# A change to a kernel

A Trainium2 kernel in raw Bass. Each change is traced through the code before it is run; then its result is given, and at the end why.

## The inputs

From the reference program:

~~~python
D_MODEL = 1024
BATCH = 1
SEQ = 256
DEPTH = 2
N_A_LAYERS = DEPTH // 2
N_B_LAYERS = DEPTH - N_A_LAYERS
RMS_EPS = 1e-6
RET_HEADS = 4
RET_QK_DIM = D_MODEL // RET_HEADS
RET_V_DIM = 2 * D_MODEL // RET_HEADS
RET_CHUNK = 128
RET_IN = 2 * RET_HEADS * RET_QK_DIM + 2 * RET_HEADS * RET_V_DIM
FFN_HIDDEN = ((8 * D_MODEL + 3 * 256 - 1) // (3 * 256)) * 256
NSA_HEADS = 16
NSA_GROUPS = 4
NSA_REP = NSA_HEADS // NSA_GROUPS
NSA_HEAD_DIM = 64
CMP_LEN = 32
CMP_STRIDE = 16
CMP_HIDDEN = 256
SEL_LEN = 64
SEL_TOPK = 16
WINDOW = 512
Q_BLOCK = 128
NSA_IN = NSA_HEADS * NSA_HEAD_DIM + 3 * NSA_HEADS
KV_SHARED_OUT = 6 * NSA_GROUPS * NSA_HEAD_DIM
REL_BUCKETS = 32
REL_MAX_DIST = 128
DEPTH_2 = 1
CTX_LEN = 256
GRID_W = 64
EPS = 1e-6
CHUNK = 128
A_GROUPS = 8
A_WIDTH = 1024
A_GROUP_DIM = A_WIDTH // A_GROUPS
N_HEADS = 16
N_KV_HEADS = 4
HEAD_DIM = 64
B_WIDTH = N_HEADS * HEAD_DIM
KV_WIDTH = N_KV_HEADS * HEAD_DIM
WINDOW_2 = 128
BLOCK = 128
ROPE_BASE = 10000.0
OFF_U = 0
def setup_inputs(seed=0):
    out = dict(first_inputs(seed))
    for name, value in second_inputs(seed + 1).items():
        if name != "x":
            out[name + "_2"] = value
    return out
def setup_inputs(seed=0):
    import zlib
    import numpy as np
    out = dict(_drawn_inputs(seed))
    spreads = {}
    factors = {'ctx_2': 8.0,
     'c_ctx_2': 8.0,
     'b_ada_2': 8.0,
     'norm1_g_2': 8.0,
     'b_merge_gate_2': 8.0,
     'gmlp_ln_g_2': 8.0,
     'gmlp_ln_b_2': 8.0,
     'b_spatial_2': 8.0,
     'attn_sink_2': 8.0,
     'w_proj_b_2': 5.398,
     'norm2_g_2': 8.0,
     'w_router_2': 3.566,
     'w_exp_gate_2': 3.777,
     'w_exp_up_2': 3.515,
     'w_exp_down_2': 3.51}
    for name, (base, spread) in spreads.items():
        noise = np.random.default_rng([zlib.crc32(name.encode()), seed]).standard_normal(out[name].shape)
        drawn = base * np.exp(spread * noise) if base else spread * noise
        out[name] = __import__('jax').numpy.asarray(drawn.astype(out[name].dtype))
    for name, factor in factors.items():
        out[name] = (out[name] * factor).astype(out[name].dtype)
    return out
~~~

## The kernel

This version passes the check below. Parts that the changes do not touch are left out, as marked.

~~~python
from contextlib import ExitStack
import numpy as np
import concourse.bass as bass
from concourse import mybir
F32 = mybir.dt.float32
F32R = mybir.dt.float32r
ALU = mybir.AluOpType
ACT = mybir.ActivationFunctionType
AX_X = mybir.AxisListType.X
P = 128
D = 1024
T = 256
DC = D // P
# ... lines 14 to 18 left out
PAIRS = HID // 256
# ... lines 20 to 35 left out
UNIT = 2048
RING = 6
EUNIT = 4096
# ... lines 39 to 59 left out
U_RET = 0
# ... lines 61 to 69 left out
U_IN2 = U_F1 + 3 * PAIRS
U_PA = U_IN2 + IN2 // 256
U_PB = U_PA + 4
# ... lines 73 to 79 stand in the diff
_at = 0
for _name, _n in [("mix_pre0", 8), ("mix_pre1", 8), ("mix_post0", 8), ("mix_post1", 8), ("ffn_pre0", 8),
                  ("ffn_pre1", 8), ("ffn_post0", 8), ("ffn_post1", 8), ("kv_norm", 8), ("norm1", 8),
# ... lines 83 to 100 left out
X_RET, X_RO, X_F0, X_H0, X_KV, X_NQ, X_NO, X_F1, X_H1, X_IN2 = 0, 8, 16, 24, 25, 33, 41, 45, 53, 54
# ... lines 102 to 106 left out
TURN_BANKS = {N_POST0: (0, 1, 2, 3), N_POSTF0: (0, 1, 2, 3), N_POST1: (4, 5, 6, 7), N_POSTF1: (4, 5, 6, 7)}
ADDED = {N_PRE0: (0,), N_PREF0: (0,), N_PRE1: (0,), N_PREF1: (0,), N_IN2: (0, 3)}
RS_NO = {N_PRE0: 0, N_PREF0: 1, N_PRE1: 2, N_PREF1: 3, N_IN2: 4}
POST_NO = {N_POST0: 0, N_POSTF0: 1, N_POST1: 2, N_POSTF1: 3}
ROOT_NO = {n: n + sum(p < n for p in POST_NO) for n in range(N_MOE + 1)}
KV_BANKS = (4, 7, 5, 3, 5, 7)
IN2_BANKS = ((2, 3), (5, 6))
CBIAS_BANK = (6, 5)
FIRST_IN, BTAB_IN, REST_IN = 16, 3 * 16, 3 * 16
LN_END = 6
# ... lines 117 to 123 stand in the diff
        def sb(name, shape, dtype=F32):
            return ctx.enter_context(nc.sbuf_tensor(name, shape, dtype))
        def sem(name):
# ... lines 127 to 130 left out
        with nc.sbuf_tensor("hidden_split", [P, 2, 2, T], F32R) as f_split:
            pass
        final_gain = sb("final_gain", [P, D])
        with nc.sbuf_tensor("split_operands", [P, 3, EUNIT], F32R) as split_mem:
            pass
        late_and_tokens = sb("late_expert_slots_and_tokens", [P, 3 * EUNIT + 3 * DC * T])
# ... lines 137 to 140 left out
        x_hi = x_raw[:, 0:DC * T].rearrange("p (k t) -> p k t", k=DC)
        x_lo = x_raw[:, DC * T:2 * DC * T].rearrange("p (k t) -> p k t", k=DC)
        ada_rows = ring_tail[:, UNIT:UNIT + 512]
        cbias = ring_tail[:, UNIT + 512:UNIT + 1024].rearrange("p (h t n) -> p h t n", h=HEADS, t=2)
        vw_tok = ring_tail[:, UNIT + 1024:2 * UNIT].rearrange("p (k t) -> p k t", k=4)
# ... lines 146 to 150 left out
        cs = sb("cond_silu", [P, DC, 32])
# ... lines 152 to 154 left out
        gain = sb("mod_gain", [P, 3, DC])
        rs_tok = sb("inv_root_by_token", [P, 4])
        early = ring_tail[:, UNIT + 1024:2 * UNIT]
        w_gate = early[:, 0:384].rearrange("p (k n) -> p k n", k=DC)
# ... lines 159 to 161 left out
        smalls = sb("small_weights", [P, 2 * HD + DC * EXPERTS])
        w2v = smalls[:, 0:2 * HD].rearrange("p (c d) -> p c d", c=2)
        w_router = smalls[:, 2 * HD:].rearrange("p (k e) -> p k e", k=DC)
        gates = sb("nsa_gates", [P, HEADS, 6])
        moe_c = sb("router_constants", [P, 64])
        sink = sb("sink", [P, HEADS])
# ... lines 168 to 173 stand in the diff
        bias_dram = nc.dram_tensor("bias_skew", (HEADS, P, 384), F32).ap()
        def at(kb, *dims):
            n = int(np.prod(dims))
            o = int(kb * 256)
            assert o + n <= ARENA, (kb, dims)
# ... lines 179 to 209 left out
        o_n = at(24, DC, T)
# ... lines 211 to 214 left out
        q_n = at(0, DC, T)
# ... lines 216 to 221 left out
        cst = spare[:, 800:896].rearrange("p (i n) -> p i n", i=6)
        ada_slots = [ring_tail[:, 0:UNIT], sq.rearrange("p k t -> p (k t)"), at(32, UNIT), at(40, UNIT)]
# ... lines 224 to 229 stand in the diff
        ctx_rs = at(45, T)
        o_w = at(0, DC, T)
        va = at(8, 2, D)
        ln_g = at(16, D)
        ln_b = at(20, D)
        ga = at(8, DC, T)
        gb = at(16, DC, T)
# ... lines 237 to 240 left out
        ya = at(32, DC, T)
        q_w = at(40, DC, T)
        kd2 = at(48, GROUPS, 2, T)
        kw_raw = at(56, 2, 512)
# ... lines 245 to 271 left out
        used = sem("dense_used")
        hi_ready = sem("weights_hi_ready")
        lo_ready = sem("weights_lo_ready")
        xhi_ready = sem("tokens_hi_ready")
        xlo_ready = sem("tokens_lo_ready")
# ... lines 277 to 308 left out
        ctx_act = sem("ctx_act")
        ctx_mm = sem("ctx_mm")
# ... lines 311 to 314 left out
        ctx_ready = sem("ctx_ready")
# ... lines 316 to 318 left out
        kc_ev = sem("kc_ev")
# ... lines 320 to 364 left out
        va_ev = sem("va_ev")
# ... lines 366 to 370 left out
        qw_ev = sem("qw_ev")
# ... lines 372 to 374 left out
        vw_ev = sem("vw_ev")
# ... lines 376 to 416 left out
        def slot8(U):
            return ring[U % RING].rearrange("p (k n) -> p k n", k=8)
        def slot4(U):
            return ring[U % RING].rearrange("p (k n) -> p k n", k=4)
        def half_src(w, n0, half):
            return w.rearrange("(k p) n -> p k n", p=P)[:, 4 * half:4 * half + 4, n0:n0 + 512]
# ... lines 423 to 426 left out
        def xe_place(j):
            part, k = divmod(j, 8)
            bank = ((6, 6, 7, 7, 5, 5, 6, 6), (6, 6, 7, 7, 6, 6, 7, 7))[part][k]
# ... lines 430 to 433 left out
        def parts_of(U):
            b = SPLIT_NO[U] % 2
            return [w[:, b, :].rearrange("p (k n) -> p k n", k=8) for w in (w_hi, w_lo)]
        @block.sync
        def _(sp):
            def load(U, src, k, round_=0):
                dst = {8: slot8, 4: slot4, 2: slot2}[k](U) if k else ring[U % RING]
                V = U - RING
                if V in WHOLE:
                    sp.wait_ge(used, V + 1 + round_ * 6)
                elif V >= 0:
                    sp.wait_ge(lo_ready, 2 * SPLIT_NO[V] + 2 + round_ * 12)
                sp.dma_start(dst, src).then_inc(landed[U % RING], 16)
# ... lines 447 to 450 left out
            for half in range(2):
                k = slice(4 * half, 4 * half + 4)
                sp.dma_start(h[:, k, :], a["x_rows"].rearrange("p (k t) -> p k t", k=DC)[:, k, :]).then_inc(x_in[half], 16)
                sp.dma_start(slot8(U_RET)[:, k, :], first[:, k, :]).then_inc((half_landed, landed[0])[half], 16)
# ... lines 455 to 461 left out
            def load_ada(n):
# ... lines 463 to 465 left out
                elif n == 8:
                    sp.wait_ge(xhi_ready, X_RO + 8)
                    sp.wait_ge(xlo_ready, X_RO + 8)
# ... lines 469 to 489 left out
            for u, c in enumerate((0, 1, 2, 4, 3, 5)):
                load(U_KV + u, col_src(a["kv_w"], 256 * c), 8)
            for u in range(2):
                for kind, w in enumerate(("cmp_w1_k", "cmp_w1_v")):
                    load(U_W1 + 2 * u + kind, a[w].rearrange("(c p) n -> p c n", p=P)[:, 8 * u:8 * u + 8, :], 8)
            for u in range(4):
                load(U_NQ + u, col_src(a["nsa_w_in"], 256 * u), 8)
            for half in range(2):
                for k in range(4 * half, 4 * half + 4):
                    load(ADA_UNITS[k], ada_v[:, k, 0:UNIT], 0)
                for u in range(2 * half, 2 * half + 2):
                    load(NO_UNITS[u], row_src(a["nsa_w_out"], u), 2)
            for u in range(5):
                load(U_F1 + u, a["ffn_units1"][u], 0)
            with sp.Fori(0, (PAIRS - 3) // 2) as i:
                for u in range(5, 11):
                    unit = a["ffn_units1"][bass.ds(i * 6 + u, 1)]
                    load(U_F1 + u, unit.rearrange("u p n -> p (u n)"), 0, i)
# ... lines 508 to 515 stand in the diff
                for u in range(4):
                    load(U0 + u, row_src(a[w], u), 2)
                if U0 == U_PB:
# ... lines 519 to 523 left out
                    sp.wait_ge(xlo_ready, X_PA + 4)
                    load_expert(1)
            sp.wait_ge(lo_ready, 2 * SPLIT_NO[U_PB + 3] + 2)
# ... lines 527 to 529 left out
            for g, U in ((5, U_WO + 1), (3, U_WO + 3)):
                sp.wait_ge(lo_ready, 2 * SPLIT_NO[U] + 2)
                load_expert(g)
            sp.wait_ge(used, U_END - 1)
            load_expert(7)
            sp.wait_ge(used, U_END)
# ... lines 536 to 546 left out
        def taken(eng, U, r=0):
            eng.wait_ge(used, r * 6 + (U + 1) if not isinstance(r, int) else U + 1)
        def split_hi(act, U, r=0):
            n = SPLIT_NO[U]
            act.wait_ge(landed[U % RING], r * (96 // RING) + 16 * (U // RING + 1))
            if n >= 2:
                taken(act, SPLIT_UNITS[n - 2], r)
            for q in range(2):
                c = slice(q * UNIT // 2, (q + 1) * UNIT // 2)
                act.activation(w_hi[:, n % 2, c], ring[U % RING][:, c], ACT.Copy).then_inc(hi_ready, 1)
        def split_lo(dve, U, r=0):
            n = SPLIT_NO[U]
            for q in range(2):
                c = slice(q * UNIT // 2, (q + 1) * UNIT // 2)
                dve.wait_ge(hi_ready, r * 12 + (2 * n + q + 1))
                dve.tensor_tensor(w_lo[:, n % 2, c], ring[U % RING][:, c], w_hi[:, n % 2, c],
                                  ALU.subtract).then_inc(lo_ready, 1)
        JOINTS = {N_POST0: U_F0 + 1, N_POSTF0: U_KV + 1, N_POST1: U_F1 + 1, N_POSTF1: U_IN2 + 1}
        def quarter_hi_split(act, U, i):
            c = slice(i * UNIT // 4, (i + 1) * UNIT // 4)
            act.activation(w_hi[:, SPLIT_NO[U] % 2, c], ring[U % RING][:, c],
                           ACT.Copy).then_inc((quarter_hi, hi_ready)[i % 2], 1)
        def quarter_lo_split(dve, n, i):
# ... lines 570 to 573 left out
            elif i:
                dve.wait_ge(quarter_hi, list(JOINTS).index(n) + 1)
            ins = dve.tensor_tensor(w_lo[:, s % 2, c], ring[U % RING][:, c], w_hi[:, s % 2, c], ALU.subtract)
            if i % 2:
                ins.then_inc(lo_ready, 1)
        def pair_hi(act, u, src):
            act.activation(x_hi[:, 2 * (u % 4):2 * (u % 4) + 2, :], src, ACT.Copy).then_inc(xhi_ready, 1)
        def pair_lo(dve, x0, u, src):
            dve.wait_ge(xhi_ready, x0 + u + 1)
            c = slice(2 * (u % 4), 2 * (u % 4) + 2)
            dve.tensor_tensor(x_lo[:, c, :], src, x_hi[:, c, :], ALU.subtract).then_inc(xlo_ready, 1)
        def two_chunks(v, u):
            return v[:, 2 * u:2 * u + 2, :]
        def split_tokens_hi(act, src, ready):
            for k in range(DC):
                act.wait_ge(xn_ready, ready + k + 1)
                act.activation(x_hi[:, k, :], src[:, k, :], ACT.Copy).then_inc(xhi_ready, 1)
        def token_lo(dve, x0, src, k):
            dve.wait_ge(xhi_ready, x0 + k + 1)
            dve.tensor_tensor(x_lo[:, k, :], src[:, k, :], x_hi[:, k, :], ALU.subtract).then_inc(xlo_ready, 1)
# ... lines 594 to 621 left out
        def _(pe):
            def take(U, r=0):
                pe.wait_ge(landed[U % RING], r * (96 // RING) + 16 * (U // RING + 1))
# ... lines 625 to 639 left out
            def col_products(U, bank, place, r=0, x0=None):
                n = SPLIT_NO[U]
                hi, lo = parts_of(U)
                for b in range(2):
                    for k in range(8):
                        if b == 0 and k % 4 == 0:
                            pe.wait_ge(lo_ready, r * 12 + (2 * n + k // 4 + 1))
                        if b == 0 and x0 is not None:
                            pe.wait_ge(xlo_ready, x0 + k + 1)
# ... lines 649 to 652 left out
                mm.then_inc(used, 1)
            def col_T(U, bank, r=0, x0=None):
                col_products(U, bank, lambda b, w, x: (w[:, b * P:b * P + P], x), r, x0)
            def col_tok(U, bank, x0=None):
                col_products(U, bank, lambda b, w, x: (x[:, b * P:b * P + P], w), 0, x0)
            def pair_products(U, banks, place, x0, n):
                def chunk(v, k):
                    hi, lo = parts_of(U + v)
                    if k % 4 == 0:
                        pe.wait_ge(lo_ready, 2 * SPLIT_NO[U + v] + k // 4 + 1)
                    for b in range(2):
                        for i, (w, x) in enumerate(((hi, x_hi), (hi, x_lo), (lo, x_hi))):
                            left, right = place(b, w[:, k, :], x[:, k, :])
                            mm = pe.matmul(ps[:, banks[v], b * T:b * T + T], left, right,
                                           start=k == 0 and i == 0 and b == 0, stop=k == 7 and i == 2,
                                           skip_group_check=True)
                    return mm
                for k in range(6):
                    pe.wait_ge(xlo_ready, x0 + k + 1)
                    chunk(0, k)
                    chunk(1, k)
                for k in range(6, 8):
                    pe.wait_ge(xlo_ready, x0 + k + 1)
                    mm = chunk(0, k)
                mm.then_inc(used, 1)
                for k in range(6, 8):
                    mm = chunk(1, k)
                mm.then_inc(used, 1)
# ... lines 681 to 683 left out
            def wide_tok(U, banks, half, x0=None):
                n = SPLIT_NO[U]
                hi, lo = [w[:, n % 2, :].rearrange("p (k n) -> p k n", k=4) for w in (w_hi, w_lo)]
                for k, t in ((k, t) for k in range(4) for t in range(2)):
                    if t == 0 and k % 2 == 0:
                        pe.wait_ge(lo_ready, 2 * n + k // 2 + 1)
                    if t == 0 and x0 is not None:
                        pe.wait_ge(xlo_ready, x0 + 4 * half + k + 1)
                    for i, (x, w) in enumerate(((x_hi, hi), (x_hi, lo), (x_lo, hi))):
                        mm = pe.matmul(ps[:, banks[t], :], x[:, 4 * half + k, t * P:t * P + P], w[:, k, :],
                                       start=half == 0 and k == 0 and i == 0, stop=half == 1 and k == 3 and i == 2)
                mm.then_inc(used, 1)
            def row_T(U, x, banks, first, last, r=0, free=None):
                n = SPLIT_NO[U]
                hi, lo = [w.rearrange("p k n -> p (k n)").rearrange("p (c n) -> p c n", c=2) for w in parts_of(U)]
                pe.wait_ge(lo_ready, r * 12 + (2 * n + 2))
# ... lines 700 to 709 left out
                mm.then_inc(used, 1)
            def row_tok(U, x, banks, first, last, r=0, free=None):
                n = SPLIT_NO[U]
                hi, lo = [w.rearrange("p k n -> p (k n)").rearrange("p (c n) -> p c n", c=2) for w in parts_of(U)]
                pe.wait_ge(lo_ready, r * 12 + (2 * n + 2))
                for b in range(4):
# ... lines 716 to 718 left out
                    for c in range(2):
                        for i, (v, w) in enumerate(((x[0], hi), (x[0], lo), (x[1], hi))):
                            mm = pe.matmul(ps[:, banks[b], :], v[:, c, t * P:t * P + P], w[:, c, 512 * half:512 * half + 512],
                                           start=first and c == 0 and i == 0, stop=last and c == 1 and i == 2,
                                           skip_group_check=True)
# ... lines 724 to 754 left out
            hi, lo = parts_of(U_RET)
            for k in range(8):
# ... lines 757 to 759 left out
                for b in range(2):
                    for i, (w, x) in enumerate(((hi, x_hi), (hi, x_lo), (lo, x_hi))):
                        mm = pe.matmul(ps[:, 5, b * T:b * T + T], w[:, k, b::2], x[:, k, :],
                                       start=k == 0 and i == 0 and b == 0, stop=k == 7 and i == 2,
                                       skip_group_check=True)
# ... lines 765 to 815 left out
            for hd in range(RET_HEADS):
# ... lines 817 to 821 left out
                for e in range(4):
                    o = ps[:, 2 + e // 2, (e % 2) * T:(e % 2) * T + T]
                    c0 = hd * RET_V + e * P
                    pe.matmul(o, v_r[:, 0, c0:c0 + P], sT[:, hd % 2, 0:T], start=e % 2 == 0, stop=False,
                              skip_group_check=True)
                    mm = pe.matmul(o[:, P:T], v_r[:, 1, c0:c0 + P], sT[:, hd % 2, T:T + P], start=False, stop=True,
                                   skip_group_check=True)
# ... lines 829 to 904 left out
            for w in range(2):
                for kind in range(2):
                    take(U_W1 + 2 * w + kind)
                for c in range(8):
                    for kind in range(2):
# ... lines 910 to 912 left out
                        if c == 7:
                            mm.then_inc(used, 1)
            def half_unit(U, bank, b):
                hi, lo = parts_of(U)
                if b == 0:
                    pe.wait_ge(lo_ready, 2 * SPLIT_NO[U] + 2)
# ... lines 919 to 922 left out
                if b:
                    mm.then_inc(used, 1)
# ... lines 925 to 952 left out
            pe.wait_ge(ctx_act, 2)
# ... lines 954 to 988 left out
            def n_values(p):
# ... lines 990 to 998 left out
                for br in range(2):
                    for odd, o, d, g in outs:
                        pe.matmul(o, v_n[:, br, 0, d], n_pT[(2 * p + odd) % 4][:, br, 0:T], start=br == 0, stop=False,
                                  skip_group_check=True)
                    for odd, o, d, g in outs:
                        pe.matmul(o[:, P:T], v_n[:, br, 1, d], n_pT[(2 * p + odd) % 4][:, br, T:T + P], start=False, stop=False,
                                  skip_group_check=True)
                rows = slice(32 * (p % 4), 32 * (p % 4) + 32)
                pe.matmul(ps[:, 6, 0:T], vc[rows, p // 4, :], n_pc[rows, p // 4, :], start=False, stop=True,
                          skip_group_check=True).then_inc(s_pv, 2)
# ... lines 1009 to 1070 left out
            mm.then_inc(ctx_mm, 1)
            turn_rows(N_POST1, 1)
            pe.wait_ge(wr_set, 2)
            pe.matmul(ps[:, 1, 0:EXPERTS], ones[:], wr_sum, start=True, stop=False, skip_group_check=True)
            by_half = gs2.rearrange("p (i m c) -> p c i m", i=2, c=2)
            for b in range(2):
                for half in range(2):
                    pe.matmul(ps[64 * half:64 * half + 64, 1, 16 + 8 * b:24 + 8 * b], ident[:, b::2],
# ... lines 1079 to 1111 stand in the diff
                for c in range(2):
                    mm = pe.matmul(ps[:, 6, c * T:c * T + T], tab("perm"), src[:, c * T:c * T + T],
                                   start=True, stop=True)
                mm.then_inc(qp_mm, 1)
            for u in range(4):
                if u:
                    pe.wait_ge(*((ua_ev, u - 1) if u >= 2 else (qw_ev, 1)))
# ... lines 1119 to 1125 stand in the diff
                        for t in range(2):
                            mm = pe.matmul(ps[:, g // 2, (g % 2) * T + t * P:(g % 2) * T + t * P + P],
                                           va[:, t, g * P:g * P + P], ws[:, g, :], start=True, stop=True)
                        if g % 2:
                            mm.then_inc(sp_mm, 1)
            for u in range(4):
                pe.wait_ge(*((qw_ev, u) if u >= 2 else (ua_ev, 3 + u)))
                col_T(U_Q + u, 5 + 2 * (u % 2))
                if u:
                    turn_pairs(u, q_w[:, 2 * u - 2:2 * u, :].rearrange("p a t -> p (a t)"))
            def gate_half(u, b):
                n = SPLIT_NO[U_G + u]
                hi, lo = parts_of(U_G + u)
                if b == 0:
                    pe.wait_ge(*((gt_ev, u) if u else (qw_ev, 5)))
                    pe.wait_ge(lo_ready, 2 * n + 2)
                for k in range(8):
                    for i, (w, x) in enumerate(((hi, x_hi), (hi, x_lo), (lo, x_hi))):
                        mm = pe.matmul(ps[:, 7, b * T:b * T + T], w[:, k, b * P:b * P + P], x[:, k, :],
                                       start=k == 0 and i == 0, stop=k == 7 and i == 2)
                if b:
                    mm.then_inc(used, 1)
# ... lines 1148 to 1178 left out
            pe.wait_ge(vw_ev, 2)
# ... lines 1180 to 1196 left out
            for u in range(4):
                pe.wait_ge(xlo_ready, X_PA + u + 1)
# ... lines 1199 to 1204 left out
            def lg_partial(ks):
                for k in ks:
                    pe.wait_ge(x2_done, k // 2 + 1)
                    j = 32 * (k % 4)
                    mm = pe.matmul(ps[j:j + 32, 5, 0:T], wr_gained[:, k, :], h[:, k, :], start=k < 4, stop=k >= 4,
                                   skip_group_check=True)
                return mm
            def ss_partial(ks):
                for k in ks:
                    pe.wait_ge(sq_ready, 4 * N_MOE + k // 2 + 1)
                    j = 32 * (k % 4)
                    mm = pe.matmul(ps[j:j + 32, 4, 0:T], ones[:, 0:32], sq[:, k, :], start=k < 4, stop=k >= 4,
                                   skip_group_check=True)
# ... lines 1218 to 1256 left out
            pe.matmul(ps[:, 4, 0:2 * EXPERTS], tab("tri"), e_small[:, 1, 0:2 * EXPERTS], start=True, stop=False,
                      skip_group_check=True)
            pe.matmul(ps[:, 4, EXPERTS:2 * EXPERTS], ones[:], m[0], start=False, stop=True,
                      skip_group_check=True).then_inc(r_pos, 1)
# ... lines 1261 to 1352 left out
        def _(act):
# ... lines 1354 to 1367 left out
            def tokens_hi(posted, name, U):
                for k in range(DC):
                    act.wait_ge(h_ready, POST[posted] + k + 1)
                    act.activation(x_hi[:, k, :], h[:, k, :], ACT.Copy, scale=col(name, k)).then_inc(xhi_ready, 1)
# ... lines 1372 to 1380 left out
            for half in range(2):
                act.wait_ge(x_in[half], 16)
                for k in range(4 * half, 4 * half + 4):
                    act.activation(x_hi[:, k, :], h[:, k, :], ACT.Copy, scale=col("mix_pre0", k)).then_inc(xhi_ready, 1)
                act.wait_ge((half_landed, landed[0])[half], 16)
                c = slice(half * UNIT // 2, (half + 1) * UNIT // 2)
                act.activation(w_hi[:, 0, c], ring[0][:, c], ACT.Copy).then_inc(hi_ready, 1)
# ... lines 1388 to 1393 left out
            def ada_rows_out(i, bank):
# ... lines 1395 to 1398 left out
                act.activation(ada_rows, ps[:, bank, :], ACT.Copy).then_inc(ada_ev, 1)
# ... lines 1400 to 1451 left out
            def post(n, last, U):
# ... lines 1453 to 1470 left out
                act.activation(post_rows(3), rows, ACT.Copy, scale=pst[:, 9:10]).then_inc(y_copied, 1)
                for i in (1, 2):
                    quarter_hi_split(act, U + 1, i)
            def cbias_out(t):
                act.activation(cbias[:, :, t, 0:N_CMP], ps[:, CBIAS_BANK[t], 0:N_CMP * HEADS].rearrange("p (n h) -> p h n", n=N_CMP),
                               ACT.Copy).then_inc(cbias_ev, 1)
# ... lines 1477 to 1479 left out
            act.activation(bias_rows, ps[0:HEADS, 5, 0:384], ACT.Copy).then_inc(brow_ev, 1)
            cbias_out(0)
            def ffn(f, n, between=None):
# ... lines 1483 to 1486 left out
                def hidden_hi(j, r=0):
# ... lines 1488 to 1490 left out
                    act.activation(f_hi, hidden_of(j), ACT.Copy).then_inc(fhi_ready, 1)
                def silu_and_split(j, r=0):
                    split_hi(act, out_unit(f, j - 1), r)
                    silu(j, r)
                    split_hi(act, gate_unit(f, j + 1), r)
                    split_hi(act, gate_unit(f, j + 1) + 1, r)
                    hidden_hi(j, r)
                split_hi(act, gate_unit(f, 1))
                if f:
                    act.wait_ge(ctx_mm, 1)
                    act.activation(ctx_rt, ps[:, 0, 0:T], ACT.Sqrt, scale=1.0 / D, bias=EPS).then_inc(ctx_act, 1)
                roots(n)
                split_hi(act, gate_unit(f, 1) + 1)
# ... lines 1504 to 1507 left out
                    between()
                with act.Fori(0, (PAIRS - 3) // 2) as i:
# ... lines 1510 to 1515 stand in the diff
                pair_hi(act, 0, hidden_of(10))
            ffn(0, N_PREF0)
# ... lines 1518 to 1521 left out
            split_hi(act, U_KV + 2)
# ... lines 1523 to 1526 left out
            split_hi(act, U_KV + 3)
            split_hi(act, U_KV + 4)
# ... lines 1529 to 1562 left out
            for kind in range(2):
                rows = slice(64 * kind, 64 * kind + 60)
                taken(act, U_W1 + 2 + kind)
                act.activation(cmp_hid[rows, 0:T], ps[rows, kind, 0:T], ACT.Silu).then_inc(ctx_act, 1)
# ... lines 1567 to 1581 left out
            def n_pout(hd):
# ... lines 1583 to 1585 left out
                act.activation(n_pT[hd % 4], ps[:, 4:6, 0:384], ACT.Copy).then_inc(s_trev, 1)
# ... lines 1587 to 1590 left out
            def cmp_pout(b):
                act.wait_ge(cc_pe, 2 * b + 2)
                act.activation(n_pc[:, b, :], cmp_place(b), ACT.Copy).then_inc(cc_act, 1)
# ... lines 1594 to 1639 left out
            act.dma_start(ctxn, a["ctxT"].rearrange("(k p) t -> p k t", p=P)).then_inc(ctx_in, 16)
# ... lines 1641 to 1645 left out
            for q in range(2):
                ins = act.activation(ctx_sq[:, 4 * q:4 * q + 4, :], ctxn[:, 4 * q:4 * q + 4, :], ACT.Square)
            ins.then_inc(ctx_act, 1)
# ... lines 1649 to 1656 left out
            post(N_POSTF1, U_IN2 - 1, U_IN2)
            quarter_hi_split(act, U_IN2 + 1, 3)
            squares(N_IN2, of_h, lambda q: (h_ready, POST[N_POSTF1] + 2 * q + 2))
            act.wait_ge(ctx_mm, 2)
# ... lines 1661 to 1692 stand in the diff
                    for half in range(2):
                        for odd in range(2):
                            hp, op = slice(64 * half, 64 * half + 64), slice(64 * odd, 64 * odd + 64)
                            for s in range(2):
                                act.dma_start(kd2[hp, odd::2, s, :],
                                              kw_raw[op, s, :].rearrange("p (g t) -> p g t", g=2)).then_inc(kd_in, 16)
            for u in range(4):
                taken(act, U_Q + u)
                act.activation(q_w[:, 2 * u:2 * u + 2, :].rearrange("p a t -> p (a t)"), ps[:, 5 + 2 * (u % 2), :],
                               ACT.Copy, scale=HD ** -0.5).then_inc(qw_ev, 1)
                split_hi(act, U_Q + 2 + u)
            def gate_out(u):
                taken(act, U_G + u)
                act.activation((ga if u < 4 else gb)[:, 2 * (u % 4):2 * (u % 4) + 2, :],
                               ps[:, 7, :].rearrange("p (c t) -> p c t", c=2), ACT.Copy).then_inc(gt_ev, 1)
# ... lines 1708 to 1720 left out
            def w_pout(hd):
# ... lines 1722 to 1725 left out
                act.activation(w_pT(hd), ps[:, 4:6, :].rearrange("p b (k t) -> p (b k) t", k=2),
                               ACT.Copy).then_inc(s_trev, 1)
# ... lines 1728 to 1745 left out
            act.activation(w_pT(15)[:, 2:4, :], ps[:, 1, :].rearrange("p (k t) -> p k t", k=2), ACT.Copy).then_inc(s_trev, 1)
# ... lines 1747 to 1772 left out
            act.activation(ss_part, ps[:, 4, 0:T], ACT.Copy).then_inc(ssp_ev, 1)
            act.wait_ge(fold_mm, 1)
            act.activation(st[:, 1, 0:2], ps[:, 7, 0:4:2], ACT.Sqrt, scale=1.0 / D, bias=EPS).then_inc(root_ready, 1)
# ... lines 1776 to 1786 left out
            def expert(e):
# ... lines 1788 to 1795 left out
                act.activation(e_pT, ps[:, 7, 0:T], ACT.Copy).then_inc(ep_ev, 1)
# ... lines 1797 to 1808 left out
        def _(dve):
# ... lines 1810 to 1842 left out
            def gained_lo(x0, name, k):
                dve.wait_ge(xhi_ready, x0 + k + 1)
                dve.scalar_tensor_tensor(out=x_lo[:, k, :], in0=h[:, k, :], scalar=col(name, k), in1=x_hi[:, k, :],
                                         op0=ALU.mult, op1=ALU.subtract).then_inc(xlo_ready, 1)
# ... lines 1847 to 1882 left out
            for half in range(2):
# ... lines 1884 to 1888 left out
                dve.tensor_tensor(w_lo[:, 0, c], ring[0][:, c], w_hi[:, 0, c], ALU.subtract).then_inc(lo_ready, 1)
# ... lines 1890 to 2036 left out
            def kv_out(u):
                taken(dve, U_KV + u)
                bank = KV_BANKS[u]
# ... lines 2040 to 2042 left out
            dve.wait_ge(lo_ready, 2 * SPLIT_NO[U_KV + 1] + 2)
# ... lines 2044 to 2208 left out
            def mod_norm(n, x0, src, dst, i, row, o):
                inverse(n)
                for k in range(11):
# ... lines 2212 to 2218 left out
                    if k >= 3:
                        token_lo(dve, x0, dst, k - 3)
            dve.wait_ge(gains_set, 1)
            post(N_POST1, "mix_post1", U_F1, X_F1, "ffn_pre1")
            def ctx_inverse():
                dve.wait_ge(ctx_act, 4)
                dve.reciprocal(ctx_rs, ctx_rt).then_inc(ctx_inv, 1)
            ffn(1, N_PREF1, ctx_inverse)
            post(N_POSTF1, "ffn_post1", U_IN2)
            add_squares(N_IN2)
            for i in (2, 3):
# ... lines 2230 to 2237 stand in the diff
                    ins = dve.bn_stats(st[:, 0, 6 * (2 * t + c):6 * (2 * t + c) + 6], va[:, t, 512 * c:512 * c + 512])
            ins.then_inc(ln_seq, 1)
            dve.wait_ge(ln_seq, 1)
# ... lines 2241 to 2247 stand in the diff
            dve.wait_ge(ln_in, 64)
            for t in range(2):
# ... lines 2250 to 2256 stand in the diff
            ins.then_inc(ln_seq, 1)
            dve.wait_ge(ln_seq, 5)
# ... lines 2259 to 2273 left out
            def gmlp(b):
# ... lines 2275 to 2279 left out
                                  bs[:, 2 * b:2 * b + 2, :].unsqueeze(2).to_broadcast([P, 2, 2, P]),
                                  ALU.add).then_inc(sp_add, 1)
# ... lines 2282 to 2288 stand in the diff
            gmlp(1)
            split_lo(dve, U_Q)
            gmlp(2)
            split_lo(dve, U_Q + 1)
            gmlp(3)
            split_lo(dve, U_Q + 2)
            rotate_q(0)
            split_lo(dve, U_Q + 3)
            rotate_q(1)
            split_lo(dve, U_G)
# ... lines 2299 to 2483 left out
        def _(pool):
# ... lines 2485 to 2508 left out
            pool.wait_ge(ctx_act, 3)
            for i, n in enumerate((4, 2)):
# ... lines 2511 to 2518 left out
            for q in range(2):
                c = ctxn[:, 4 * q:4 * q + 4, :]
                for i, (v, op) in enumerate(((ctx_rs.unsqueeze(1), ALU.mult),
                                             (gain[:, 1, 4 * q:4 * q + 4].unsqueeze(2), ALU.mult),
                                             (mod[:, 1, 4 * q:4 * q + 4].unsqueeze(2), ALU.add))):
                    pool.wait_ge(f_hidden, PAIRS + 4 + 3 * q + i)
# ... lines 2525 to 2530 stand in the diff
                pool.tensor_tensor(S, S, st[:, hd % 4, 24:26].unsqueeze(2).to_broadcast([P, 2, 512]),
                                   ALU.mult).then_inc(s_p, 1)
# ... lines 2533 to 2655 left out
~~~

## The check

Each version is built for the chip and then run in the instruction-level simulator with its race detector on. The run must end, and the outputs must be finite and agree with the reference within bounds. A version can fail by a data race, a semaphore race, a deadlock, NaN or inf, wrong values, a read of memory that it has not written, or a refusal by the build. The simulator fills memory that was never written with NaN and refuses most reads of bytes that still belong to an earlier tile.

## Change 1, to the kernel above

~~~diff
--- before.py
+++ after.py
@@ -73,7 +73,7 @@
 U_WO = U_PB + 4
 U_END = U_WO + 4
 WHOLE = set(range(U_W1, U_NQ)) | set(ADA_UNITS)
-U_K, U_V, U_UA, U_Q, U_G = [U_IN2 + i for i in (4, 5, 6, 10, 14)]
+U_K, U_V, U_VA, U_UA, U_Q, U_G = [U_IN2 + i for i in (0, 1, 2, 6, 10, 14)]
 SPLIT_UNITS = [U for U in range(U_END) if U not in WHOLE]
 SPLIT_NO = {U: i for i, U in enumerate(SPLIT_UNITS)}
 COLS = {}
@@ -117,7 +117,7 @@
 R_ROOT, R_NEG, R_AFF = 1, 4, 6
 R_MASK = R_AFF + 1 + 2 * (CAP // 8)
 R_MASKT = R_MASK + 1
-IN2_ORDER = [4, 5, 6, 7, 12, 13, 0, 1, 2, 3, 8, 9, 10, 11] + list(range(14, 22))
+IN2_ORDER = [12, 13, 4, 5, 6, 7, 0, 1, 2, 3, 8, 9, 10, 11] + list(range(14, 22))
 def program(nc, a, out):
     ctx = ExitStack()
     with ctx:
@@ -168,6 +168,8 @@
         table_of = sb("table_of", [P, 1])
         st = sb("softmax_stats", [P, 4, 32])
         ARENA = 62 * 256
+        with nc.sbuf_tensor("context_split", [P, ARENA], F32R) as arena_split:
+            pass
         arena = sb("arena", [P, ARENA])
         ps = ctx.enter_context(nc.psum_tensor("ps", [P, 8, 512], F32))
         gate_dram = nc.dram_tensor("gate_turned", (D,), F32).ap()
@@ -224,6 +226,7 @@
         ada_accs = [ring_tail[:, UNIT:2 * UNIT], ring_tail[:, 0:UNIT]]
         hid_kT = spare[:, 896:1016]
         hid_vT = ada_rows.rearrange("p (c g h n) -> p c g h n", c=2, g=GROUPS, h=4)
+        ctx_hi, ctx_lo = [arena_split[:, 256 * kb:256 * kb + DC * T].rearrange("p (k t) -> p k t", k=DC) for kb in (8, 32)]
         ctxn = at(48, DC, T)
         ctx_sq = at(32, DC, T)
         ctx_rt = at(44, T)
@@ -508,8 +511,8 @@
             for u in range(29, 33):
                 load(U_F1 + u, a["ffn_units1"][u], 0)
             for u, c in enumerate(IN2_ORDER):
-                if u < 4:
-                    load(U_IN2 + u, half_src(a["w_in_2"], D + 512 * (u // 2), u % 2), 4)
+                if 2 <= u < 6:
+                    load(U_IN2 + u, half_src(a["w_in_2"], D + 512 * (u // 2 - 1), u % 2), 4)
                 else:
                     load(U_IN2 + u, col_src(a["w_in_2"], 256 * c), 8)
             for U0, w in ((U_PA, "w_proj_a_2"), (U_PB, "w_proj_b_2"), (U_WO, "w_out_2")):
@@ -1079,33 +1082,56 @@
                               by_half[:, half], start=False, stop=True, skip_group_check=True)
             pe.transpose(ps[0:DC, 1, 64:64 + P], mod[:, 0, 40:48], ident).then_inc(brow_mm, 1)
             ffn(1, U_F1, X_F1, N_PREF1)
-            def keys(src, bank, ks):
-                for b, k in ks:
-                    mm = pe.matmul(ps[:, bank, b * T:b * T + T], slot8(U_K)[:, k, b * P:b * P + P], src[:, k, :],
-                                   start=k == 0, stop=k == 7)
+            def ctx_keys(each):
+                hi, lo = parts_of(U_K)
+                for b, k in each:
+                    for i, (w, x) in enumerate(((hi, ctx_hi), (hi, ctx_lo), (lo, ctx_hi))):
+                        mm = pe.matmul(ps[:, 0, b * T:b * T + T], w[:, k, b * P:b * P + P], x[:, k, :],
+                                       start=k == 0 and i == 0, stop=k == 7 and i == 2)
                 return mm
-            def values(src, bank, t, ks):
-                for k in ks:
-                    mm = pe.matmul(ps[:, bank, t * T:t * T + T], src[:, k, t * P:t * P + P],
-                                   slot8(U_V)[:, k, :], start=k == 0, stop=k == 7)
+            def ctx_values(t):
+                hi, lo = parts_of(U_V)
+                for k in range(8):
+                    if k % 4 == 0:
+                        pe.wait_ge(lo_ready, 2 * SPLIT_NO[U_V] + k // 4 + 1)
+                    for i, (x, w) in enumerate(((ctx_hi, hi), (ctx_hi, lo), (ctx_lo, hi))):
+                        mm = pe.matmul(ps[:, 1, t * T:t * T + T], x[:, k, t * P:t * P + P], w[:, k, :],
+                                       start=k == 0 and i == 0, stop=k == 7 and i == 2)
+                return mm
+            def own_keys(k):
+                hi, lo = parts_of(U_K)
+                for b in range(2):
+                    for i, (w, x) in enumerate(((hi, x_hi), (hi, x_lo), (lo, x_hi))):
+                        mm = pe.matmul(ps[:, 7, b * T:b * T + T], w[:, k, b * P:b * P + P], x[:, k, :],
+                                       start=k == 0 and i == 0 and b == 0, stop=k == 7 and i == 2, skip_group_check=True)
+                return mm
+            def own_values(k):
+                hi, lo = parts_of(U_V)
+                for t in range(2):
+                    for i, (x, w) in enumerate(((x_hi, hi), (x_hi, lo), (x_lo, hi))):
+                        mm = pe.matmul(ps[:, 4, t * T:t * T + T], x[:, k, t * P:t * P + P], w[:, k, :],
+                                       start=k == 0 and i == 0 and t == 0, stop=k == 7 and i == 2, skip_group_check=True)
                 return mm
             turn_rows(N_POSTF1, 0)
-            pe.wait_ge(ctx_ready, 2)
-            take(U_K)
+            pe.wait_ge(ctx_ready, 4)
+            pe.wait_ge(lo_ready, 2 * SPLIT_NO[U_K] + 2)
             each = [(b, k) for b in range(2) for k in range(8)]
-            keys(ctxn, 0, each[:3])
+            ctx_keys(each[:3])
             turn_rows(N_POSTF1, 1)
-            keys(ctxn, 0, each[3:]).then_inc(ctx_mm, 1)
-            take(U_V)
-            values(ctxn, 1, 0, range(4))
+            ctx_keys(each[3:]).then_inc(ctx_mm, 1)
             norm(N_IN2)
-            values(ctxn, 1, 0, range(4, 8))
-            values(ctxn, 1, 1, range(8)).then_inc(ctx_mm, 1)
+            ctx_values(0)
+            for k in range(8):
+                pe.wait_ge(xlo_ready, X_IN2 + k + 1)
+                mm = own_keys(k)
+                if k < 6:
+                    own_values(k)
+            mm.then_inc(used, 1)
+            own_values(6)
+            own_values(7)
+            ctx_values(1).then_inc(used, 1)
             for u in range(4):
-                wide_tok(U_IN2 + u, IN2_BANKS[u // 2], u % 2, x0=X_IN2 if u < 2 else None)
-            pe.wait_ge(kc_ev, 1)
-            col_T(U_K, 7)
-            col_tok(U_V, 4)
+                wide_tok(U_VA + u, IN2_BANKS[u // 2], u % 2)
             def turn_pairs(n, src):
                 pe.wait_ge(qw_ev, n + 1)
                 pe.wait_ge(*((q_sin, n) if n else (vw_ev, 1)))
@@ -1119,7 +1145,7 @@
                 col_T(U_UA + u, 5 + 2 * (u % 2))
                 if u == 0:
                     turn_pairs(0, kw_raw[:, 0, :])
-                if u == 1:
+                if u == 2:
                     pe.wait_ge(ln_seq, LN_END)
                     pe.wait_ge(ln_in, 64)
                     for g in range(A_GROUPS):
@@ -1510,6 +1536,11 @@
                     silu_and_split(2, i)
                     silu_and_split(3, i)
                 split_hi(act, out_unit(f, 9))
+                if f:
+                    for q in range(2):
+                        act.wait_ge(ctx_ready, q + 1)
+                        act.activation(ctx_hi[:, 4 * q:4 * q + 4, :], ctxn[:, 4 * q:4 * q + 4, :],
+                                       ACT.Copy).then_inc(ctx_act, 1)
                 silu(10)
                 split_hi(act, out_unit(f, 10))
                 act.wait_ge(f_hidden, base + 11)
@@ -1661,32 +1692,34 @@
             act.activation(kw_raw[:, 1, :], ps[:, 0, :], ACT.Copy).then_inc(kc_ev, 1)
             roots(N_IN2)
             split_tokens_hi(act, xn, XN[N_IN2])
-            act.wait_ge(ctx_mm, 3)
+            taken(act, U_K)
+            split_hi(act, U_VA)
+            act.activation(kw_raw[:, 0, :], ps[:, 7, :], ACT.Copy).then_inc(qw_ev, 1)
+            taken(act, U_V)
+            split_hi(act, U_VA + 1)
             act.activation(vw_tok[:, 2:4, :], ps[:, 1, :].rearrange("p (t n) -> p t n", t=2),
                            ACT.Copy).then_inc(vw_ev, 1)
+            act.activation(vw_tok[:, 0:2, :], ps[:, 4, :].rearrange("p (t n) -> p t n", t=2),
+                           ACT.Copy).then_inc(vw_ev, 1)
             for u in range(4):
-                taken(act, U_IN2 + u)
+                taken(act, U_VA + u)
                 if u % 2:
                     for t in range(2):
                         act.activation(va[:, t, 512 * (u // 2):512 * (u // 2) + 512], ps[:, IN2_BANKS[u // 2][t], :],
                                        ACT.Gelu_apprx_tanh).then_inc(va_ev, 1)
-                split_hi(act, U_IN2 + u + 2)
-            taken(act, U_K)
-            act.activation(kw_raw[:, 0, :], ps[:, 7, :], ACT.Copy).then_inc(qw_ev, 1)
-            split_hi(act, U_UA)
+                split_hi(act, U_VA + u + 2)
+            taken(act, U_UA)
+            split_hi(act, U_UA + 2)
             act.wait_ge(ln_seq, 2)
             act.activation(st[:, 0, 28:30], st[:, 0, 24:28].rearrange("p (t c) -> p t c", c=2)[:, :, 1],
                            ACT.Sqrt, bias=EPS).then_inc(ln_root, 1)
-            taken(act, U_V)
-            act.activation(vw_tok[:, 0:2, :], ps[:, 4, :].rearrange("p (t n) -> p t n", t=2),
-                           ACT.Copy).then_inc(vw_ev, 1)
-            split_hi(act, U_UA + 1)
             for u in range(4):
                 taken(act, U_UA + u)
                 act.activation(ya[:, 2 * u:2 * u + 2, :],
                                ps[:, 5 + 2 * (u % 2), :].rearrange("p (c t) -> p c t", c=2),
                                ACT.Gelu_apprx_tanh).then_inc(ua_ev, 1)
-                split_hi(act, U_UA + 2 + u)
+                if u:
+                    split_hi(act, U_UA + 2 + u)
                 if u == 2:
                     act.wait_ge(q_rot, 1)
                     act.wait_ge(kc_ev, 1)
@@ -2230,8 +2263,10 @@
                 quarter_lo_split(dve, N_POSTF1, i)
             mod_norm(N_IN2, X_IN2, h, xn, 0, 0, 0)
             dve.wait_ge(lo_ready, 2 * SPLIT_NO[U_IN2 + 1] + 2)
-            for U in (U_IN2 + 2, U_IN2 + 3, U_K, U_V):
-                split_lo(dve, U)
+            for u in range(4):
+                split_lo(dve, U_VA + u)
+            split_lo(dve, U_UA)
+            split_lo(dve, U_UA + 1)
             dve.wait_ge(va_ev, 4)
             for t in range(2):
                 for c in range(2):
@@ -2241,7 +2276,7 @@
             for t in range(2):
                 ins = dve.bn_aggr(st[:, 0, 24 + 2 * t:26 + 2 * t], st[:, 0, 12 * t:12 * t + 12])
             ins.then_inc(ln_seq, 1)
-            split_lo(dve, U_UA)
+            split_lo(dve, U_UA + 2)
             dve.wait_ge(ln_root, 1)
             dve.reciprocal(st[:, 0, 30:32], st[:, 0, 28:30]).then_inc(ln_seq, 1)
             dve.wait_ge(ln_seq, 3)
@@ -2250,7 +2285,6 @@
                 ins = dve.tensor_scalar(va[:, t, :], va[:, t, :], st[:, 0, 24 + 2 * t:25 + 2 * t],
                                         st[:, 0, 30 + t:31 + t], ALU.subtract, ALU.mult)
             ins.then_inc(ln_seq, 1)
-            split_lo(dve, U_UA + 1)
             dve.wait_ge(ln_seq, 4)
             for t in range(2):
                 ins = dve.tensor_tensor(va[:, t, :], va[:, t, :], ln_g, ALU.mult)
@@ -2282,7 +2316,6 @@
                 dve.wait_ge(sp_add, b + 1)
                 y = ya[:, 2 * b:2 * b + 2, :].rearrange("p g (t q) -> p g t q", t=2)
                 dve.tensor_tensor(y, y, spatial, ALU.mult).then_inc(ya_done, 1)
-            split_lo(dve, U_UA + 2)
             rotate(0, kw_raw[:, 0, :])
             split_lo(dve, U_UA + 3)
             gmlp(0)
@@ -2525,6 +2558,10 @@
                     if i:
                         pool.wait_ge(ctx_step, 2 + 2 * q + i)
                     pool.tensor_tensor(c, c, v.to_broadcast([P, 4, T]), op).then_inc(ctx_step if i < 2 else ctx_ready, 1)
+            for q in range(2):
+                pool.wait_ge(ctx_act, 5 + q)
+                c = slice(4 * q, 4 * q + 4)
+                pool.tensor_tensor(ctx_lo[:, c, :], ctxn[:, c, :], ctx_hi[:, c, :], ALU.subtract).then_inc(ctx_ready, 1)
             for hd in range(HEADS):
                 S = w_s[hd % 4]
                 pool.wait_ge(s_inv, hd + 1)
~~~

### Trace

1. Hunks in order.
- U_K, U_V become U_IN2+0 and +1. U_VA is +2 and U_UA stays +6.
- IN2_ORDER puts columns 12, 13 first.
- An F32R alias `arena_split` is declared at the arena's address.
- ctx_hi sits at kb 8–16, ctx_lo at kb 32–40.
- Half-row loads move to u = 2..5.
- PE: context keys (bank 0) and values (bank 1) use split operands. Own keys go to bank 7 and own values to bank 4, before wide_tok. `kc_ev` and `take` waits go. The spatial product moves from u == 1 to u == 2.
- ACT: copies into ctx_hi, `ctx_act` 5 and 6; the IN2 section is reordered.
- DVE: split_lo order changes in four hunks.
- Pool: ctx_lo subtraction, `ctx_ready` 3 and 4.

2. Do loads match units? u = 0, 1 take IN2_ORDER 12, 13, the entries that U_K and U_V had at indices 4 and 5. For u = 2..5, `u // 2 - 1` gives 0, 0, 1, 1 and `u % 2` gives 0, 1, 0, 1, the same four half sources. From u = 6 the order is unchanged. This closes.

3. Could the ctx chain deadlock? PAIRS is 2816/256 = 11. Pool's context steps wait `f_hidden` up to PAIRS+4+3+2 = PAIRS+9, nine hiddens of the second FFN. ACT waits `ctx_ready` 1 and 2 just before silu(10), with silus 0..9 already issued, so nine hiddens need nothing later from ACT. `ctx_act` counts 2 (Silu), 3 (Square), 4 (Sqrt), then 5 and 6; pool waits 5+q. `ctx_ready` then reaches 4, the value PE waits for. All increments of `ctx_ready` come from pool in its order. No cycle appears in the printed lines.

4. Who owns the bytes of ctx_hi and ctx_lo? ctx_lo covers ctx_sq (kb 32), whose readers finished before `ctx_mm` 1, which precedes the root, the inverse and pool's steps. ctx_hi covers kb 8–16, later `va`. The first gelu into va waits `taken(act, U_VA + 1)`, later on PE than `ctx_values(1)`. ya at kb 32 is written after U_UA. The placement of xn is in left-out lines, so nothing is concluded from it. kd2 covers ctxn only after ACT has waited on matmuls that depended on `ctx_ready` 4.

5. Are the K and V operands ready? PE waits `lo_ready, 2 * SPLIT_NO[U_K] + 2` between the two turn_rows calls. The DVE post that splits U_IN2 is left out, so its place cannot be traced. U_V is waited on in halves inside `ctx_values(0)`, and DVE issues quarters 2 and 3 before mod_norm. own_keys(k) waits `xlo_ready, X_IN2 + k + 1`. The first of those follows the norm, and hence all of h and the use of banks 4..7 by the turns. Dropping the `kc_ev` wait leaves bank 7 covered that way.

6. Do the accumulation flags hold? The own groups start once per bank (b == 0 or t == 0, k == 0, i == 0). The second half finds its bits clear and overwrites, as the Trainium skill's PSUM page states for two groups sharing a bank. In bank 0 and bank 1 the second group starts after the first has ended, and only bits are cleared, not data. `used` increments once after own_keys(7), giving U_K+1, and once after ctx_values(1), giving U_V+1. split_hi(U_VA) and split_hi(U_VA+1) wait for exactly those values, so w_hi is not overwritten early.

7. Banks of wide_tok: IN2_BANKS is ((2, 3), (5, 6)). U_VA+0 and +1 fill banks 2, 3; U_VA+2 and +3 fill 5, 6. The next writer of bank 5 is `col_T(U_UA + u, 5 + 2 * (u % 2))` with u = 0. What holds it until ACT has read bank 5? The loop's wait stands under `if u:`, so u = 0 has none. Inside col_products the first wait is `lo_ready, 2n + 1` for U_UA, and x0 is None.

8. Which ACT instructions stand before hi_ready of U_UA now? The loop, run by hand:
- u = 0: taken(U_VA), split_hi(U_VA+2).
- u = 1: taken(U_VA+1), gelus of banks 2 and 3, split_hi(U_VA+3).
- u = 2: taken(U_VA+2), split_hi(U_VA+4), and U_VA+4 = U_IN2+6 = U_UA.
- u = 3: taken(U_VA+3), gelus of banks 5 and 6 (va_ev 3, 4), split_hi(U_UA+1).
The U_UA hi split therefore precedes the read of banks 5 and 6. In the old code split_hi(U_UA) stood after taken(U_K), after all four gelus, so lo_ready carried that order to PE.

9. Could DVE restore the order? It issues split_lo for U_VA..U_VA+3, then `split_lo(dve, U_UA)` and `split_lo(dve, U_UA + 1)`, and only then `dve.wait_ge(va_ev, 4)`. The U_UA low split waits hi_ready of U_UA alone. It can finish while PE still multiplies U_VA+3. PE ends U_VA+3, increments used, and may start `start=True` products into `ps[:, 5, 0:256]` at once. ACT, released by that same used value, begins its gelu of `ps[:, 5, :]`. No semaphore joins the gelu to the write. The first half of col_T could be held up only at k = 4, by lo_ready 2n+2, also ahead of the gelu.

10. Does another wait cover it? qw_ev 1 and vw_ev are incremented before the va loop on ACT and say nothing of the gelus. `turn_pairs(0, ...)` writes bank 6 after waits on qw_ev 1 and vw_ev 1, so bank 6 has the same gap against the t = 1 gelu. Bank 7 at u = 1 waits qw_ev 1, which is the copy out of own keys. The spatial product at u = 2 waits LN_END, which follows va_ev 4, so banks 0..3 are covered.

11. The PSUM page says the chip does not arbitrate a PE write against an ACT read of one bank × quadrant; it raises a collision error and reads come back wrong. The overlap on bank 5 is unordered in the printed code and its two sides are released by the same event. The forecast is a data race found by the detector on bank 5, ahead of any wrong value in va. The left-out DVE post remains a lesser doubt.

Verdict before the run: it fails with a data race (chance of passing: 5 in 100).

### Result

The version failed with a data race.

~~~text
PsumBankConflict: PSUM bank conflict (core 0): Activation READ(ps) and the earlier PE WRITE(ps) both use PSUM bank 5, partitions 0-31, and nothing orders them: the earlier instruction is PE instruction #5154 and engine Activation is only synchronized with PE instructions through #5149.
Prior Instruction I-4817 :  PE Matmult out=[dt.float32@ps_set+2560:[[4096, 128], [1, 256]]] in=[dt.float32r@split_operands_set+10496:[[12288, 128], [1, 256]], dt.float32r@split_operands_set+256:[[12288, 128], [1, 128]]] start_tensor_calc=False stop_tensor_calc=False tile_size=(128, 128) tile_position=(0, 0) 
Current Instruction I-9682 : ACT Activation wait:S[dense_used]>=130 out=[dt.float32@arena_set+2560:[[15872, 128], [1, 512]]] in=[dt.float32@ps_set+2560:[[4096, 128], [1, 512]], 0, 1, 0] func=ActivationFunctionType.Gelu_apprx_tanh  update:S[va_ev]++1
~~~

## Trying a fix

Steps 7 to 9 found it: ACT's gelu of bank 5, released by `dense_used` >= 130, is unordered against PE #5154, a `col_T(U_UA, 5)` product; ACT's synchronization ends at #5149. PE must wait for `va_ev` 4, which also closes step 10's bank 6 gap.

~~~diff
--- before.py
+++ after.py
@@ -1133,4 +1133,5 @@
             for u in range(4):
                 wide_tok(U_VA + u, IN2_BANKS[u // 2], u % 2)
+            pe.wait_ge(va_ev, 4)
             def turn_pairs(n, src):
                 pe.wait_ge(qw_ev, n + 1)
~~~

The four gelus give `va_ev` exactly 4, so the wait puts both bank 5 and bank 6 reads before the U_UA products and `turn_pairs(0, ...)`. ACT reaches the last gelu needing only U_VA+3 and the landing of U_UA, neither behind the new wait, so no cycle is seen. The remaining risk is a later fault, such as an arena overlap or a wait in left-out lines, that this first stop hid. Chance of passing: 84 in 100.

The patched version passed the check.

The pass bears out that no other fault was hidden behind bank 5 in the simulator; the patched version was not run on a chip. The patch cures the fault and keeps the whole change. `va_ev` 3 would do for `col_T(U_UA, 5)`, with `va_ev` 4 before `turn_pairs(0, ...)`; the patch gives up the overlap of those first products with the bank 6 gelu. No run tested the bank 6 part alone.

## Why change 1 failed

The Trainium skill's PSUM page decides it: two engines on one bank × quadrant must be ordered by a semaphore. Before the change `lo_ready` carried that order: the hi splits of U_V (`split_hi(act, U_IN2 + u + 2)` at u = 3) and of U_UA both stood after the four gelus, and PE waited for the low split of U_V and the first half of U_UA's before its first U_UA product. No wait in `col_T` names `va_ev`. A chip would be harmed where the accesses overlap: a collision error and wrong reads.

The trace in hindsight. Steps 8 and 9 decided it, and they hold. Step 10's second gap, `turn_pairs(0, ...)` writing bank 6 against the t = 1 gelu, was not reported, as the run stopped on bank 5; in the patched version the same wait orders it. Steps 3, 4 and 5 rested partly on left-out lines: the `f_hidden` increments, the place of xn, and the DVE post that splits U_IN2. The patched version keeps those parts and met no fault in the simulator.

To carry over. When a change moves an operand split, or another instruction that raises a semaphore, ahead of a PSUM evacuation on the same engine, check whether that semaphore, directly or through a third engine, was what kept the next matmul into that bank behind the evacuation.
